# A change to a kernel

A Trainium2 kernel in raw Bass. Each change is traced through the code before it is run; then its result is given, and at the end why.

## The inputs

From the reference program:

~~~python
D_MODEL = 2048
BATCH = 1
SEQ = 1024
DEPTH = 1
DEC_BATCH = 8
DEC_SEQ = 1
PAST_LEN = 256
PAGE_SIZE = 128
SSM_WIDTH = D_MODEL // 2
SSM_GROUP_SIZE = 16
SSM_GROUPS = SSM_WIDTH // SSM_GROUP_SIZE
SSM_STATE = 64
DT_MIN = 1e-3
DT_MAX = 1e-1
SB_HEAD_DIM = 128
SB_WIDTH = D_MODEL // 2
SB_HEADS = SB_WIDTH // SB_HEAD_DIM
SB_SCALE = 1.0 / math.sqrt(SB_HEAD_DIM)
SB_BIAS_LO = -7.0
SB_BIAS_HI = -5.0
Q_BLOCK = 128
RMS_EPS = 1e-6
SPLITS = (SSM_WIDTH, 2 * SSM_WIDTH, 2 * SSM_WIDTH + SB_WIDTH, 2 * SSM_WIDTH + 2 * SB_WIDTH,
          2 * SSM_WIDTH + 3 * SB_WIDTH, 2 * SSM_WIDTH + 4 * SB_WIDTH,
          2 * SSM_WIDTH + 4 * SB_WIDTH + D_MODEL)
N_IN = 2 * SSM_WIDTH + 4 * SB_WIDTH + 2 * D_MODEL
kernel_name = 'hybrid_s5_stickbreaking_gated_step'
~~~

The reference program's inputs, by name, type and shape:

~~~text
x_prompt: float32 [1, 1024, 2048]
x_sample: float32 [8, 1, 2048]
cache_k: float32 [1, 20, 128, 8, 128]
cache_v: float32 [1, 20, 128, 8, 128]
state_ssm_re: float32 [1, 8, 64, 64]
state_ssm_im: float32 [1, 8, 64, 64]
page_table: int32 [8, 2]
norm_g: float32 [1, 2048]
w_in: float32 [1, 2048, 10240]
ssm_A_re: float32 [1, 64, 64]
ssm_A_im: float32 [1, 64, 64]
ssm_log_dt: float32 [1, 64]
ssm_B_re: float32 [1, 64, 64, 16]
ssm_B_im: float32 [1, 64, 64, 16]
ssm_C_re: float32 [1, 64, 16, 64]
ssm_C_im: float32 [1, 64, 16, 64]
ssm_D: float32 [1, 1024]
glu_w: float32 [1, 1024, 1024]
glu_b: float32 [1, 1024]
sb_bias: float32 [1, 8]
w_branch_a: float32 [1, 1024, 2048]
w_branch_b: float32 [1, 1024, 2048]
w_out: float32 [1, 2048, 2048]
norm_f: float32 [2048]
~~~

## The kernel

This version passes the check below. Parts that the changes do not touch are left out, as marked.

~~~python
import math
import numpy as np
import concourse.bass as bass
from concourse import mybir
F32 = mybir.dt.float32
F32R = mybir.dt.float32r
I32 = mybir.dt.int32
ALU = mybir.AluOpType
ACT = mybir.ActivationFunctionType
AX = mybir.AxisListType
P = 128
D_MODEL, SEQ, NEW = 2048, 1024, 8
TOK = SEQ + NEW
WIDTH = D_MODEL // 2
HEADS, HEAD = 8, 128
GROUPS, GC, STATE = 64, 16, 64
N_PAGES, PAGE = 2, 128
KT = D_MODEL // P
CK = 8
FT = WIDTH // P
NB = 3
NC = TOK // NB
CH = 8
NCH = SEQ // CH
HG = 4
EPS = 1e-6
# ... lines 27 to 33 stand in the diff
DVE_A = 176
PRIMED = 1
TILES = 10
CHUNKS = 2 * TILES
PTS = 8 * TILES
U, Q, K, V, ZB, ZA, GB0, GB1, GA0, GA1 = range(TILES)
def weight_column(tile, i):
    at = {U: 0, ZA: 1, Q: 2, K: 3, V: 4, ZB: 5}
    if tile in at:
        return at[tile] * WIDTH + i * P
    base = 6 * WIDTH + (D_MODEL if tile in (GB0, GB1) else 0)
    return base + i * 2 * P + (P if tile in (GA1, GB1) else 0)
class Carve:
    def __init__(self, buf):
        self.buf, self.at = buf, 0
    def take(self, cols, parts=P):
        a = self.buf[0:parts, self.at:self.at + cols]
        self.at += cols
        assert self.at <= WORK, self.at
        return a
class Chain:
    def __init__(self, eng, sem, base=0):
        self.eng, self.sem, self.base, self.n = eng, sem, base, 0
    def __call__(self, *instructions):
        for ins in instructions:
            self.n += 1
            ins.then_inc(self.sem, 1)
        self.eng.wait_ge(self.sem, self.base + self.n)
def build(stack, nc, x_prompt, x_sample, cache_k, cache_v, st_re, st_im, page_table, norm_g, w_in, A_re, A_im, log_dt,
          B_re, B_im, C_re, C_im, Dw, glu_w, glu_b, sb_bias, w_a, w_b, w_out, norm_f,
          y_prompt, y_sample, k_prompt, v_prompt, k_sample, v_sample, re_prompt, im_prompt, re_sample, im_sample):
    def sb(name, shape, dt=F32):
        return nc.alloc_sbuf_tensor(name, shape, dt)
    def sem(name):
        return nc.alloc_semaphore(name)
    def dram(name, shape):
        return nc.dram_tensor(name, shape, F32, kind="Internal").ap()
    x_at = (nc.sbuf_base + 31) // 32 * 32
    XH = sb("x_high", [P, KT, TOK], F32R)
    xl_at = (nc.sbuf_base + 31) // 32 * 32
    XL = sb("x_low", [P, KT, TOK], F32R)
    raw = [sb(f"w_raw{b}", [P, CK, P]) for b in range(2)]
    hi = [sb("w_high0", [P, CK, P], F32R)]
    hi1_at = (nc.sbuf_base + 31) // 32 * 32
    hi.append(sb("w_high1", [P, CK, P], F32R))
# ... lines 79 to 84 left out
    work = sb("work", [P, WORK])
    ident = sb("ident", [P, P])
# ... lines 87 to 103 left out
    B0 = sb("first_inputs", [P, P])[:, :]
    pages = sb("pages", [1, NEW * N_PAGES], I32)
    acc = [nc.alloc_psum_tensor(f"acc{s}", [P, NB, 512], F32) for s in range(2)]
    side = nc.alloc_psum_tensor("side", [P, 2, 512], F32)
# ... lines 108 to 147 left out
    M1 = m_flat[:, 0:512].rearrange("p (g q) -> p g q", g=HG)
    M2 = m_flat[:, 512:1024].rearrange("p (g q) -> p g q", g=HG)
    Kt = m_flat[0:GC, 0:HG * 15 * GC].rearrange("p (g q) -> p g q", g=HG)
    T1, T2 = m_flat[:, 0:512], m_flat[:, 512:1024]
    N1 = c.take(HG * 9 * GC).rearrange("p (g q) -> p g q", g=HG)
    N2 = c.take(HG * 9 * GC).rearrange("p (g q) -> p g q", g=HG)
# ... lines 154 to 164 left out
    Bc, Bm = c.take(HG * GC), c.take(HG * GC)
# ... lines 166 to 172 left out
    B0T = c.take(P)
# ... lines 174 to 189 left out
    gb = [c.take(TOK) for _ in range(2)]
    Zs = c.take(2 * 64)
    rows_o = stage[0][0:NEW, 0:WIDTH]
    one_hot = stage[1][:, 2 * P:4 * P]
    select = nc.alloc_sbuf_tensor_at("row_select", [P, 2 * P], F32R, offset=stage_at + TOK * 4)
    ozs = c.take(HEADS * NEW)
    ysum = gb[0]
    c = Carve(work)
    kv = [c.take(2 * WIDTH) for _ in range(2)]
    qbc = [c.take(WIDTH) for _ in range(2)]
    sz = [c.take(TOK) for _ in range(2)]
    ga = sz
    SLOT, USE = (0, 1, 2, 3, 0, 1, 2, 0), (1, 1, 1, 1, 2, 2, 2, 3)
    SLOT_AT = (0, 2 * WIDTH, 4 * WIDTH, FT * TOK)
    values = [work[:, a:a + 2 * WIDTH] for a in SLOT_AT]
    split_v = nc.alloc_sbuf_tensor_at("values_split", [P, FT * TOK + 2 * WIDTH], F32R, offset=work_at)
    values_lo = [split_v[:, a:a + WIDTH] for a in SLOT_AT]
    values_hi = [split_v[:, a + WIDTH:a + 2 * WIDTH] for a in SLOT_AT]
    c = Carve(gb[1])
    s_z, s_l, s_r = c.take(256, 64), c.take(256, 64), c.take(256, 64)
    c = Carve(work)
    h = c.take(B1 * D_MODEL).rearrange("p (b n) -> p b n", b=B1)
    h2 = over_xh[:, :, EARLY:EARLY + B2 * P].rearrange("p f (b n) -> p f b n", b=B2)
    h8 = over_xl[0:NEW, :, EARLY + P:EARLY + 2 * P]
    nf, junk = over_xl[:, :, EARLY:EARLY + P], over_xl[:, :, EARLY + P:EARLY + 2 * P]
    fresh = EARLY + B2 * P
    split_xl = nc.alloc_sbuf_tensor_at("split_over_x_low", [P, KT, TOK], F32R, offset=xl_at)
    raw4 = [r[:, :, :] for r in raw] + [over_xh[:, CK * n:CK * n + CK, fresh:fresh + P] for n in range(2)]
    hi4 = [b[:, :, :] for b in hi] + [split_xl[:, CK * n:CK * n + CK, fresh:fresh + P] for n in range(2)]
    lo4 = [b[:, :, :] for b in lo] + [split_xl[:, CK * n:CK * n + CK, fresh - P:fresh] for n in range(2)]
    hi4f = [b[:, :, :].bitcast(F32) for b in hi] + [b.bitcast(F32) for b in hi4[2:4]]
    raw_loaded = [sem("raw_loaded0"), sem("raw_loaded1")]
    hi_ready, lo_ready, chunk_used = sem("hi_ready"), sem("lo_ready"), sem("chunk_used")
    stage_ready = [sem("stage_ready0"), sem("stage_ready1")]
    stage_sent = [sem("stage_sent0"), sem("stage_sent1")]
    den_ready, consts_in = sem("den_ready"), sem("consts_in")
    act_chain, pool_consts, br_a, br_b, h_rstd = [sem(s) for s in
        ("act_chain", "pool_consts", "branch_a_used", "branch_b_used", "h_rstd")]
    g_in_rows, xs_in = sem("norm_g_rows_in"), sem("x_new_in")
    pre_mm, xs_sq, xs_hi = sem("prologue_mm"), sem("x_new_squares"), sem("x_new_high")
    gcol_ready = sem("norm_g_col_ready")
    squared, var_ready, std_ready, x_scaled_v, x_tr, x_hi, x_lo = [sem(s) for s in
        ("squares", "variance", "std", "x_scaled_v", "x_transposed", "x_hi", "x_lo")]
    dve_chain, pool_chain = sem("dve_chain"), sem("pool_chain")
    dt_in, par_in, par_mm = sem("log_dt_in"), sem("param_in"), sem("param_transposed")
# ... lines 235 to 240 stand in the diff
        ("s5_u_sent", "s5_ug_in", "s5_yj_sent", "s5_yj_in", "s5_pq_mm", "s5_v_ready", "s5_y_mm",
         "s5_yj_ready", "s5_fin_ready", "s5_p_copied", "s5_scanned", "s5_swapped_in")]
    hn_ready, ys_mm, ys_ready, yt_mm, yt_ready, y_sent, st_sent = [sem(s) for s in
        ("s5_hn_ready", "s5_ys_mm", "s5_ys_ready", "s5_yt_mm", "s5_yt_ready", "s5_y_sent", "s5_state_sent")]
    at_in, v_tr, vtok_ready, k_tr, ktok_ready, new_tr, new_ready, kv_sent = [sem(s) for s in
        ("attn_in", "v_tr", "vtok_ready", "k_tr", "ktok_ready", "new_tr", "new_ready", "kv_sent")]
    sc_mm, z_ready, lr_ready, l_ready, arg_ready, w_ready, w_tr, wt_ready, pv_mm, oz_ready, oz_sent, szb_ready = [sem(s) for s in
        ("score_mm", "z_ready", "lr_ready", "log_ready", "arg_ready", "w_ready", "w_tr", "wt_ready", "pv_mm", "oz_ready",
         "oz_sent", "szb_ready")]
    xa_ready, xb_ready = sem("act_hi_ready"), sem("act_lo_ready")
    tile_in = [sem(f"tile_in{t}") for t in range(FT)]
    y_gelu = sem("y_gelu")
    sz_in, y2_ready = [sem("sz_in0"), sem("sz_in1")], sem("y2_ready")
    pg_in, pg_k, pg_v, q_in = sem("pages_in"), [sem("page_k0"), sem("page_k1")], [sem("page_v0"), sem("page_v1")], [sem("q_in0"), sem("q_in1")]
    zs_part, zs_tr, sarg_ready, sl_ready, sw_ready, sw_tr, swt_ready, spv_mm, ozs_ready = [sem(s) for s in
        ("zs_part", "zs_tr", "sarg_ready", "slog_ready", "sw_ready", "sw_tr", "swt_ready",
         "spv_mm", "ozs_ready")]
    g_in = [sem("gates_in0"), sem("gates_in1")]
    m_in_s = [sem("products_in0"), sem("products_in1")]
    ga_sent = [sem("products_sent0"), sem("products_sent1")]
    o_used = sem("o_slots_used")
    nf_in, h_norm, y_out, new_res = [sem(s) for s in ("norm_f_in", "h_norm", "y_out", "new_residual")]
    x_res = [sem(f"x_res{q}") for q in range(4)]
    raw_more = [sem("raw_loaded2"), sem("raw_loaded3")]
    h_final, h_last = sem("rows_final_dve"), sem("rows_final_act")
    o_ready, o_tr, o_added = [[sem(f"{n}{s}") for s in range(2)] for n in ("out_evacuated", "out_transposed", "out_added")]
    osm_tr = sem("out_new_tr")
    glu_n, br_n = sem("glu_gate"), sem("merged_ready")
    v_weighed, v_sum, v_hi, v_lo = sem("values_weighed"), sem("values_summed"), sem("values_high"), sem("values_low")
    pg_v2, pg_v3 = sem("page_v2"), sem("page_v3")
    GLU0 = FT * CHUNKS
    BR0 = GLU0 + FT
    BRB = BR0 + KT
    OUT0 = BR0 + 2 * KT
    HI_M = 3 * FT + 1
    STORE = (12, 14, 16, 18, 20)
    block = stack.enter_context(nc.Block())
    rawf = [r[:, :, :] for r in raw]
    xres_v = x_prompt[0]
    def f32(ap):
        return ap.bitcast(F32)
    def chunk_of(cn, last):
        if cn < CHUNKS - 4 or not last:
            return cn // 2, cn % 2
        return ((GA0, 0), (GA1, 0), (GA0, 1), (GA1, 1))[cn - (CHUNKS - 4)]
# ... lines 286 to 294 left out
    def _(sp):
# ... lines 296 to 344 left out
        def phase_a(i, last):
# ... lines 346 to 384 left out
            def s5_seeds(hf):
                g0 = i * (2 * HG) + hf * HG
                for dst, src in ((N1, t_n[0]), (N2, t_n[1])):
                    sp.dma_start(dst[:, :, 0:GC], src[:, bass.ds(g0 * GC, HG * GC)].rearrange("p (g c) -> p g c", g=HG)).then_inc(n_in, 16)
            def u_groups():
# ... lines 390 to 393 left out
                rows = t_u.rearrange("(g c) (t j) -> t c g j", c=GC, t=CH)
                for tau in range(CH):
                    sp.dma_start(Ug[tau * GC:(tau + 1) * GC], rows[CH - 1 - tau][:, :, 0:NCH]).then_inc(ug_in, 16)
                us_rows = t_us.rearrange("(f g c) b -> g c f b", f=2, g=HG)
                for g in range(HG):
                    sp.dma_start(us_diag[g * 2 * GC:g * 2 * GC + GC, :, g * NEW:(g + 1) * NEW], us_rows[g]).then_inc(ug_in, 16)
            def y_rows(hf):
                sp.wait_ge(yj_ready, i * 2 + hf + 1)
                rows = t_yj.rearrange("(g c) (t j) -> t c g j", c=GC, t=CH)
                for t in range(CH):
                    sp.dma_start(rows[t][:, hf * HG:(hf + 1) * HG],
                                 xy[t * GC:(t + 1) * GC, hf * 512:(hf + 1) * 512].rearrange("p (g j) -> p g j", g=HG)).then_inc(yj_sent, 16)
# ... lines 406 to 408 left out
            def toeplitz(hf):
                sp.wait_ge(kt_ready, i * 2 + hf + 1)
                sp.wait_ge(kt_pad, i * 2 + hf + 1)
                for tau in range(CH):
                    sp.dma_start(Toep[tau * GC:(tau + 1) * GC], Kt[:, :, tau * GC:(tau + CH) * GC]).then_inc(toep_in, 16)
# ... lines 414 to 686 left out
    def _(act):
# ... lines 688 to 705 left out
        nc.scalar.copy(gcol[:, :], side[:, 1, 0:KT]).then_inc(gcol_ready, 1)
# ... lines 707 to 715 left out
        nc.scalar.copy(XH[:, :, SEQ:TOK], snorm.rearrange("p (b f) -> p f b", f=KT)).then_inc(xs_hi, 1)
# ... lines 717 to 729 left out
        nc.scalar.copy(hi[0][:, :, :], raw[0][:, :, :]).then_inc(hi_ready, 1)
# ... lines 731 to 736 left out
        nc.scalar.copy(S_in.rearrange("p (g b) -> p g b", b=NEW), acc[0][:, 0, :].rearrange("p (b g) -> p g b", b=NEW)).then_inc(s_seed_ready, 1)
        for n in range(KT + 3, KT + 5):
            x_high(n)
        nc.scalar.copy(C_in[0:64].rearrange("p (a n) -> p a n", a=2), side[0:64, :, :]).then_inc(seed_ready, 1)
        for n in range(KT + 5, 2 * KT):
            x_high(n)
        def evacuate(i, t, late=False):
            act.wait_ge(chunk_used, i * CHUNKS + (CHUNKS - 1 if late else 2 * (t + 1)) + PRIMED)
            if t == U:
                act.wait_ge(s5_in, i * 192 + 96)
                nc.scalar.copy(uT.rearrange("p (t b j) -> p b j t", t=CH, b=NB), acc_v(0).rearrange("p b (j t) -> p b j t", t=CH))
                nc.scalar.copy(u_new, acc[0][:, NB - 1, NC - NEW:NC]).then_inc(u_ready, 1)
                return
            if t == ZB:
                act.wait_ge(at_in, i * 48 + 48 + PRIMED)
                nc.scalar.activation(tok3(szb), acc_v(t % 2), ACT.Silu)
                nc.scalar.activation(szb_s[:, bass.ds(i, 1), :], acc[t % 2][:, NB - 1:NB, NC - NEW:NC], ACT.Silu).then_inc(szb_ready, 1)
                return
            s, m = stage_of(t)
            if t == GB0:
                act.wait_ge(at_in, i * 48 + 48 + PRIMED)
            else:
                act.wait_ge(stage_sent[s], i * (48, 64)[s] + (32 if t == GA0 else 16 * m) + PRIMED)
            if t in (Q, K, V):
                nc.scalar.copy(tok3(stage[s][:, :]), acc_v(t % 2)).then_inc(stage_ready[s], 1)
            else:
                nc.scalar.activation(tok3(stage[s][:, :]), acc_v(t % 2), ACT.Silu if t == ZA else ACT.Sigmoid).then_inc(stage_ready[s], 1)
        def split_hi(b, loaded, used):
            act.wait_ge(raw_loaded[b], loaded)
            act.wait_ge(chunk_used, used + PRIMED)
            nc.scalar.copy(hi[b][:, :, :], raw[b][:, :, :]).then_inc(hi_ready, 1)
        def y_high(t):
            act.wait_ge(tile_in[t], 32)
            nc.scalar.copy(XH[:, t, :], f32(XL[:, t, :])).then_inc(xa_ready, 1)
        def phase_a(i, last):
            for p in range(PTS):
                if p % 4 == 0:
                    cn = p // 4 + 1
                    split_hi(cn % 2, i * (CHUNKS * 8) + 16 * (cn // 2) + 16, i * CHUNKS + cn - 1)
                if p % 8 == 0 and 0 < p < 72 and p // 8 - 1 != ZB:
                    evacuate(i, p // 8 - 1)
                if p == (76 if last else 72):
                    evacuate(i, GA0, last)
                if last:
                    for t in range(1, FT):
                        if p == Y_AT[t]:
                            y_high(t)
                if p == ZB_AT:
                    evacuate(i, ZB)
# ... lines 786 to 796 stand in the diff
                        nc.scalar.copy(fo, side[0:HG, 1, 0:P]).then_inc(fin_ready, 1)
                        nc.scalar.copy(xy[:, hf * 512:(hf + 1) * 512], side[:, 0, :]).then_inc(yj_ready, 1)
                    if p == YS[hf]:
                        act.wait_ge(ys_mm, 2 * i + hf + 1)
                        if hf == 1:
                            act.wait_ge(st_sent, i * 320 + 160 + PRIMED)
                        nc.scalar.copy(ysT[:, hf * 64:(hf + 1) * 64], side[0:NEW, 1, 0:64])
                        nc.scalar.copy(SO, side[0:HG * NEW, 0, 0:P]).then_inc(ys_ready, 1)
                if p == YT + 1:
                    act.wait_ge(yt_ready, 2 * i + 2)
                    nc.scalar.activation(xy, xy, ACT.Gelu).then_inc(y_gelu, 1)
                if p == VT:
                    act.wait_ge(v_tr, i + 1)
                    nc.scalar.copy(vtok, side_flat).then_inc(vtok_ready, 1)
                if p == NTR:
                    act.wait_ge(new_tr, i + 1)
                    nc.scalar.copy(smp, side[0:NEW, 0, 0:3 * P]).then_inc(new_ready, 1)
                for qb in range(8):
                    w = P * (qb + 1)
                    if p == EXP[qb]:
                        act.wait_ge(arg_ready, 8 * i + qb + 1 + PRIMED)
                        nc.scalar.activation(zb[qb % 2][:, 0:w], zb[qb % 2][:, 0:w], ACT.Exp).then_inc(w_ready, 1)
                    if p == WT[qb]:
                        act.wait_ge(w_tr, 8 * i + qb + 1)
                        nc.scalar.copy(wT[:, 0:w], side_flat[:, 0:w]).then_inc(wt_ready, 1)
                if last and p == EXP[6]:
                    y_high(0)
                for qb in range(8):
                    w = P * (qb + 1)
                    if p == SC[qb]:
                        act.wait_ge(lr_ready, 8 * i + qb + 1)
                        nc.scalar.activation(lk[:, 0:w], lk[:, 0:w], ACT.Exp).then_inc(act_chain, 1)
                        act.wait_ge(act_chain, 8 * i + qb + 1)
                        nc.scalar.activation(lk[:, 0:w], lk[:, 0:w], ACT.Ln, bias=1.0).then_inc(l_ready, 1)
            evacuate(i, GA1)
        with act.Fori(0, FT - 1) as i:
            phase_a(i, False)
        phase_a(FT - 1, True)
        for f in range(FT):
            split_hi((f + 1) % 2, 16 * ((GLU0 + f + 1) // 2 + 1), GLU0 + f)
            act.wait_ge(chunk_used, GLU0 + f + 1 + PRIMED)
            if f < 2:
                act.wait_ge(stage_sent[f], FT * (48, 64)[f] + PRIMED)
            else:
                act.wait_ge(xb_ready, FT + f - 1)
            nc.scalar.activation(tok3(stage[f % 2][:, :]), acc_v(f % 2), ACT.Sigmoid, bias=glub[:, f:f + 1]).then_inc(glu_n, 1)
            act.wait_ge(y2_ready, f + 1)
            nc.scalar.copy(XH[:, FT + f, :], stage[f % 2][:, :]).then_inc(xa_ready, 1)
        def branch_hi(n):
            split_hi((n + 1) % 2, 16 * ((BR0 + n + 1) // 2 + 1), BR0 + n)
        def o_high(t):
            act.wait_ge(tile_in[t], 48)
            nc.scalar.copy(XH[:, t, 0:SEQ], f32(XL[:, t, 0:SEQ])).then_inc(xa_ready, 1)
        def weigh_second_page(b):
            act.wait_ge((pg_v + [pg_v2, pg_v3])[SLOT[b]], 32 * USE[b])
            for hd in range(HEADS):
                page = values[SLOT[b]][:, WIDTH + hd * HEAD:WIDTH + (hd + 1) * HEAD]
                w = 64 + b * HEADS + hd
                last_op = nc.scalar.mul(page, page, Zs[:, w:w + 1])
            last_op.then_inc(v_weighed, 1)
        def values_high(b):
            act.wait_ge(v_sum, b + 1)
            nc.scalar.copy(values_hi[SLOT[b]], values[SLOT[b]][:, 0:WIDTH]).then_inc(v_hi, 1)
        for n in range(KT):
# ... lines 861 to 868 left out
            if n == 11:
                act.wait_ge(sw_tr, 1)
                nc.scalar.copy(Zs, side[:, 0, 0:N_PAGES * 64]).then_inc(swt_ready, 1)
# ... lines 872 to 888 left out
            if n == KT - 1:
                act.wait_ge(spv_mm, NEW)
                nc.scalar.copy(rows_o.rearrange("p (a n) -> p a n", a=2), side[0:NEW, :, :]).then_inc(swt_ready, 1)
                act.wait_ge(ozs_ready, 1)
                nc.scalar.copy(XH[:, 0:HEADS, SEQ:TOK], ozs.rearrange("p (t b) -> p t b", b=NEW)).then_inc(xa_ready, 1)
        def merged_hi(t):
            act.wait_ge(br_n, t + 1)
            if t < FT:
                nc.scalar.copy(XH[:, FT + t, :], stage[t % 2][:, :]).then_inc(xa_ready, 1)
            else:
                if t < KT - 1:
                    act.wait_ge(o_used, t - FT + 1)
                nc.scalar.copy(XH[:, t - FT, :], M[t - FT]).then_inc(xa_ready, 1)
# ... lines 902 to 912 left out
        def last_hi(m):
# ... lines 914 to 918 left out
            nc.scalar.copy(hi4[m % 4], raw4[m % 4]).then_inc(hi_ready, 1)
        def evacuate_out(half, j, s):
            act.wait_ge(chunk_used, j * 4 + (OUT0 + 32 * half + 2 * s + 2) + PRIMED)
            act.wait_ge(o_tr[s], j + 8 * half + PRIMED)
            if half == 0:
                nc.scalar.copy(outs_new[:, bass.ds(j * 2 + s, 1), :], acc[s][:, 1, LATE - NEW:LATE].unsqueeze(1))
                nc.scalar.copy(stage[s][:, 0:2 * LATE].rearrange("p (a n) -> p a n", a=2), acc[s][:, 0:2, 0:LATE]).then_inc(o_ready[s], 1)
            else:
                nc.scalar.copy(stage[s][:, 0:EARLY], acc[s][:, 0, 0:EARLY]).then_inc(o_ready[s], 1)
# ... lines 928 to 969 left out
    def _(pool):
        nc.gpsimd.memset(zero1[:, :], 0.0).then_inc(pool_chain, 1)
        nc.gpsimd.memset(ident[:, :], 0.0).then_inc(pool_chain, 1)
# ... lines 973 to 976 left out
        nc.gpsimd.affine_select(out=ident[:, :], in_=ident[:, :], compare_op=ALU.not_equal, fill=1.0, base=0,
# ... lines 978 to 1044 left out
                step(G.tensor_tensor(rho, sr_, sr_, ALU.mult))
                sc_, ss_, sr_ = er, ei, rho
                if _ < 2:
                    step(G.tensor_copy(T[8], er))
                    step(G.tensor_copy(T[9], ei))
                    step(G.tensor_copy(T[10], rho))
                    sc_, ss_, sr_ = T[8], T[9], T[10]
        pool.wait_ge(den_ready, 1)
        decay()
        pool.wait_ge(den_ready, 2)
        sine_cosine()
        transition()
        input_weight()
        powers()
        step(G.tensor_scalar(ei[64:128], ei[64:128], -1.0, None, ALU.mult))
        table_steps = 3 + step.n
        PER = 2 * POOL_HALF
        with pool.Fori(0, FT) as i:
            for hf in range(2):
                step = Chain(pool, pool_chain, i * PER + (table_steps + hf * POOL_HALF))
                pool.wait_ge(s5_in, i * 192 + 96 * (hf + 1))
                if hf == 0:
                    pool.wait_ge(oz_ready, 8 * i + PRIMED)
                else:
                    pool.wait_ge(y_mm, 2 * i + 1)
                pwv = pw.rearrange("p (a g) -> p a g", a=12)
                step(nc.gpsimd.tensor_copy(pwv[:, 0:7, :], tab[:, :, bass.ds(i * (2 * HG) + hf * HG, HG)]))
                step(nc.gpsimd.tensor_tensor(Bm[64:128, :], zero1[64:128, :].broadcast_to([64, HG * GC]), Bm[64:128, :], ALU.subtract))
                def wide(a, n):
                    return pwv[:, a, :].unsqueeze(2).broadcast_to([P, HG, n])
                def cmul(o1, o2, x1, x2, cr, ci, n, sign, done=None):
                    t = [q[:, 0:HG * n].rearrange("p (g n) -> p g n", g=HG) for q in PT]
                    step(nc.gpsimd.tensor_tensor(t[0], x1, wide(cr, n), ALU.mult),
                         nc.gpsimd.tensor_tensor(t[1], x2, wide(ci, n), ALU.mult),
                         nc.gpsimd.tensor_tensor(t[2], x2, wide(cr, n), ALU.mult),
                         nc.gpsimd.tensor_tensor(t[3], x1, wide(ci, n), ALU.mult))
                    first, second = (ALU.subtract, ALU.add) if sign > 0 else (ALU.add, ALU.subtract)
                    if done is None:
                        step(nc.gpsimd.tensor_tensor(o1, t[0], t[1], first),
                             nc.gpsimd.tensor_tensor(o2, t[2], t[3], second))
                    else:
                        step(nc.gpsimd.tensor_tensor(o1, t[0], t[1], first))
                        nc.gpsimd.tensor_tensor(o2, t[2], t[3], second).then_inc(done, 1)
                        pool.wait_ge(done, 2 * i + hf + 1)
                def square(cr, ci, dr, di):
# ... lines 1090 to 1097 stand in the diff
                cmul(M1[:, :, 0:GC], M2[:, :, 0:GC], BcX, BmX, 2, 3, GC, 1)
                for n, cr, ci in doubled:
                    w = n * GC
                    cmul(M1[:, :, w:2 * w], M2[:, :, w:2 * w], M1[:, :, 0:w], M2[:, :, 0:w], cr, ci, w, 1,
                         m_ready if n == 4 else None)
                    if n == 1:
                        square(0, 1, 4, 5)
                    if n == 2:
                        square(4, 5, 10, 11)
                pool.wait_ge(n_in, i * 64 + 32 * (hf + 1))
                for n, cr, ci in doubled:
                    w = n * GC
                    cmul(N1[:, :, w:2 * w], N2[:, :, w:2 * w], N1[:, :, 0:w], N2[:, :, 0:w], cr, ci, w, -1)
                cmul(N1[:, :, 8 * GC:9 * GC], N2[:, :, 8 * GC:9 * GC], N1[:, :, 4 * GC:5 * GC], N2[:, :, 4 * GC:5 * GC], 10, 11, GC, -1,
                     n_ready)
                if hf == 1:
                    pool.wait_ge(hn_ready, 2 * i + 1)
                tA = [q[:, 0:HG * NEW].rearrange("p (g b) -> p g b", g=HG) for q in PT]
                step(nc.gpsimd.tensor_tensor(tA[0], h12[:, 0], wide(0, NEW), ALU.mult),
                     nc.gpsimd.tensor_tensor(tA[1], h12[:, 1], wide(1, NEW), ALU.mult))
                nc.gpsimd.tensor_tensor(hA, tA[0], tA[1], ALU.subtract).then_inc(ha_ready, 1)
                pool.wait_ge(ha_ready, 2 * i + hf + 1)
                assert step.n == POOL_HALF, step.n
    @block.vector
    def _(dve):
        V = nc.vector
        step = Chain(dve, dve_chain)
        for s in (oz_ready, arg_ready, o_added[0], o_added[1]):
            dve.sem_inc(s, PRIMED)
        def rsqrt(var, std, out, w, ch):
            ch(V.reciprocal(out, std))
            ch(V.tensor_tensor(w, out, out, ALU.mult))
            ch(V.tensor_tensor(w, w, var, ALU.mult))
            ch(V.tensor_scalar(w, w, -0.5, 1.5, ALU.mult, ALU.add))
            ch(V.tensor_tensor(out, out, w, ALU.mult))
        dt = T[2]
        Ar, Ai = T[0], T[1]
        Y, na, ra = T[5], T[25], T[17]
        em1, ex = T[10], T[11]
        hh, q_, sn, cs = T[12:16]
        cm1 = T[16]
        ar, ai, wr, wi, er, ei, rho = T[17:24]
        mr, t0, t1 = T[4:7]
        den, part = T[24], T[26]
        def exp_parts(x, n, r, p, s):
# ... lines 1143 to 1221 left out
            x_low(n)
        for n in range(KT + 3, 2 * KT):
            x_low(n)
        dve.wait_ge(consts_in, 16 * (3 + NEW))
        base = step.n
        def y_low(t):
            dve.wait_ge(xa_ready, t + 1)
            V.tensor_tensor(XL[:, t, :], f32(XL[:, t, :]), f32(XH[:, t, :]), ALU.subtract).then_inc(xb_ready, 1)
        def turning(i, hf, ch, powers):
            if 0 in powers:
                ch(V.tensor_copy(turn[:, 0:3, :], tab[:, 4:7, bass.ds(i * (2 * HG) + hf * HG, HG)]),
                   V.memset(Er[:, :, 0:1], 1.0), V.memset(Ei[:, :, 0:1], 0.0))
            er, ei, sq, both = turn[:, 0, :], turn[:, 1, :], turn[:, 3:5, :], turn[:, 5, :]
            for k in powers:
                w = 1 << k
                cr, ci = [turn[:, a, :].unsqueeze(2).broadcast_to([P, HG, w]) for a in range(2)]
                x1, x2 = Er[:, :, 0:w], Ei[:, :, 0:w]
                t = [q[:, 0:HG * w].rearrange("p (g n) -> p g n", g=HG) for q in TT]
                ch(V.tensor_tensor(t[0], x1, cr, ALU.mult), V.tensor_tensor(t[1], x2, ci, ALU.mult),
                   V.tensor_tensor(t[2], x2, cr, ALU.mult), V.tensor_tensor(t[3], x1, ci, ALU.mult))
                ch(V.tensor_tensor(Er[:, :, w:2 * w], t[0], t[1], ALU.subtract),
                   V.tensor_tensor(Ei[:, :, w:2 * w], t[2], t[3], ALU.add))
                if k < 6:
                    ch(V.tensor_tensor(sq[:, 0, :], er, er, ALU.mult), V.tensor_tensor(sq[:, 1, :], ei, ei, ALU.mult),
                       V.tensor_tensor(both, er, ei, ALU.mult))
                    ch(V.tensor_tensor(er, sq[:, 0, :], sq[:, 1, :], ALU.subtract), V.tensor_tensor(ei, both, both, ALU.add))
        def phase_a(i, last):
            ch = Chain(dve, dve_chain, i * DVE_A + base)
            for p in range(PTS):
                if p % 4 == 0:
                    cn = p // 4 + 1
                    split_lo(cn % 2, i * CHUNKS + cn + 1)
                if last:
                    for t in range(FT):
                        if p == Y_AT[t]:
                            y_low(t)
                for hf in range(2):
                    if p == TURN[hf]:
                        dve.wait_ge(m_ready, 1)
                        dve.wait_ge(s5_in, i * 192 + 96)
                        if hf == 1:
                            dve.wait_ge(y_mm, 2 * i + 1)
                        turning(i, hf, ch, range(5))
                    if p == TURN[hf] + 4:
                        turning(i, hf, ch, range(5, 7))
                    if p == KM[hf]:
                        dve.wait_ge(k_mm, 2 * i + hf + 1)
                        V.memset(Kt[:, :, 0:7 * GC], 0.0).then_inc(kt_pad, 1)
                    if p == PQ[hf]:
                        dve.wait_ge(pq_mm, 2 * i + hf + 1)
                        dve.wait_ge(ha_ready, 2 * i + hf + 1)
                        dve.wait_ge(toep_in, (i * 2 + (hf + 1)) * (16 * CH))
                        e_r = Er.rearrange("p g j -> p (g j)")
                        V.tensor_copy(T2, side[:, 0, :]).then_inc(p_copied, 1)
                        ch(V.tensor_tensor(T1, side[:, 0, :], e_r, ALU.mult))
                    if p == SCAN[hf]:
                        dve.wait_ge(swap_in, i * 128 + (64 * hf + 32))
                        ch(V.tensor_tensor(swapped_p, swapped_p, Ei.rearrange("p g j -> p (g j)"), ALU.mult))
                        ch(V.tensor_tensor(T1, T1, swapped_p, ALU.add))
                        for g in range(HG):
                            last_op = V.tensor_tensor_scan(T2[:, g * NCH:(g + 1) * NCH],
                                                        turn[:, 2, g:g + 1].broadcast_to([P, NCH]),
                                                        T1[:, g * NCH:(g + 1) * NCH], 0.0, ALU.mult, ALU.add)
                        last_op.then_inc(t_ready, 1)
                        dve.wait_ge(t_ready, 2 * i + hf + 1)
                        V.memset(V1[:, :, 0:1], 0.0)
                        ch(V.tensor_tensor(V1[:, :, 1:NCH + 1], Er, T2.rearrange("p (g j) -> p g j", g=HG), ALU.mult))
                    if p == ROT[hf]:
                        dve.wait_ge(swap_in, i * 128 + (64 * hf + 64))
                        tsg = swapped_t.rearrange("p (g j) -> p g j", g=HG)
                        ch(V.tensor_tensor(tsg, tsg, Ei, ALU.mult))
                        V.tensor_tensor(V1[:, :, 1:NCH + 1], V1[:, :, 1:NCH + 1], tsg, ALU.subtract).then_inc(v_ready, 1)
                    if p == YM[hf]:
                        dve.wait_ge(fin_ready, 2 * i + hf + 1)
                        V.tensor_tensor(hn, hA, side[:, 1, 256:256 + HG * NEW].rearrange("p (g b) -> p g b", g=HG), ALU.add).then_inc(hn_ready, 1)
                if p == YT:
                    dve.wait_ge(yt_mm, i + 1)
                    V.scalar_tensor_tensor(xy[:, SEQ:TOK], u_off[:, :, NCH], dcol[:, bass.ds(i, 1)], side[:, 0, 0:NEW], ALU.mult, ALU.add).then_inc(yt_ready, 1)
                    dve.wait_ge(yj_in, i * 16 + 16)
                    V.scalar_tensor_tensor(xy[:, 0:SEQ].rearrange("p (j t) -> p t j", t=CH), u_off[:, :, 0:NCH], dcol[:, bass.ds(i, 1)],
                                           y_off, ALU.mult, ALU.add).then_inc(yt_ready, 1)
                if p == KTR:
                    dve.wait_ge(k_tr, i + 1)
                    V.tensor_copy(ktok, side_flat).then_inc(ktok_ready, 1)
                for qb in range(8):
                    if p == PV[qb]:
                        if qb == 0:
                            dve.wait_ge(szb_ready, i + 1)
                        dve.wait_ge(pv_mm, 8 * i + qb + 1)
                        qs = szb[:, qb * P:(qb + 1) * P]
                        V.tensor_tensor(qs, qs, side[:, 0, 0:P], ALU.mult).then_inc(oz_ready, 1)
                for qb in range(8):
                    w = P * (qb + 1)
                    if p == ST[qb]:
# ... lines 1316 to 1369 left out
        for n in range(KT):
# ... lines 1371 to 1398 left out
            if n == KT - 1:
                dve.wait_ge(zs_tr, 2)
                last_op = V.tensor_tensor(ozs.rearrange("p (h b) -> p h b", h=HEADS),
                                          side[:, 0, 0:HEADS * NEW].rearrange("p (h b) -> p h b", h=HEADS), szb_s[:, :, :], ALU.mult)
                last_op.then_inc(ozs_ready, 1)
# ... lines 1404 to 1530 left out
    def _(pe):
        mm, tr = nc.tensor.matmul, nc.tensor.transpose
# ... lines 1533 to 1538 left out
        tr(side[:, 1, 0:KT], grow, ident[0:KT, 0:KT]).then_inc(pre_mm, 1)
        pe.wait_ge(xs_in, 16)
        tr(acc[1][:, 2, 0:P], xs, ident[:, :]).then_inc(pre_mm, 1)
# ... lines 1542 to 1545 left out
        for n in range(2):
            a_, o = A_rows[:, 64 * n:64 * n + 64], P + 64 * n
            one(side[0:64, 1, o:o + 64], a_, ident[0:64, 0:64])
            last = one(side[64:128, 1, o:o + 64], a_, ident[0:64, 0:64])
        last.then_inc(par_mm, 1)
        def x_transposes(n):
# ... lines 1552 to 1555 left out
            for b in range(4):
                if k == 0:
                    pe.wait_ge(x_scaled_v, 4 * half + b + 1)
                last = tr(x_bank(n)[:, b * P:(b + 1) * P], x_block(4 * half + b)[:, k, :], ident[:, :])
            last.then_inc(x_tr, 1)
        ALL = [(a, a * NC, NC) for a in range(NB)]
# ... lines 1562 to 1569 left out
        def first_tile():
# ... lines 1571 to 1574 left out
            for k in range(FT):
                last = tr(side_flat[:, k * P:(k + 1) * P], C_rows[:, k, :], ident[:, :])
            last.then_inc(par_mm, 1)
            for k in range(4):
                last = tr(acc[0][:, 0, k * P:(k + 1) * P], S_rows[:, k, :], ident[:, :])
# ... lines 1580 to 1583 left out
            split_ready(1)
            pe.wait_ge(s_seed_ready, 1)
            for k in range(CK):
                last_op = products(0, k, k, 0, ALL[0:1], k == 0, False)
                x_transposes(KT + 6 + k)
            for n in range(KT + 6 + CK, 2 * KT):
                x_transposes(n)
            pe.wait_ge(x_lo, 2 * KT)
            for k in range(CK):
                last_op = products(0, k, k, 0, ALL[1:], k == 0, False)
            last_op.then_inc(chunk_used, 1)
            split_ready(2)
            for k in range(CK):
                last_op = products(1, k, CK + k, 0, ALL, False, k == CK - 1)
            last_op.then_inc(chunk_used, 1)
        def acc_free(i, t):
            if t in (0, 1):
                pe.wait_ge(stage_ready[t], i * 4 + PRIMED)
                if t == 1:
                    pe.wait_ge(seed_ready, 2)
            elif t - 2 == U:
                pe.wait_ge(u_ready, i + 1)
            elif t - 2 == ZB:
                pe.wait_ge(szb_ready, i + 1)
            else:
                s, m = stage_of(t - 2)
                pe.wait_ge(stage_ready[s], i * 4 + m + 1 + PRIMED)
        def phase_a(i, last, steps):
            for p in steps:
                cn = p // 4
                t, half = chunk_of(cn, last)
                if p % 4 == 0:
                    if half == 0:
                        acc_free(i, t)
                    split_ready(i * CHUNKS + cn + 1)
                for kk in (2 * (p % 4), 2 * (p % 4) + 1):
                    k = half * CK + kk
                    last_op = products(cn % 2, kk, k, t % 2, ALL, k == 0, k == KT - 1)
                if p % 4 == 3:
                    last_op.then_inc(chunk_used, 1)
                for hf in range(2):
                    if p == BT[hf]:
                        pe.wait_ge(m_ready, 2 * i + hf + 1)
                        if hf == 0:
                            pe.wait_ge(oz_ready, 8 * i + PRIMED)
# ... lines 1629 to 1642 stand in the diff
                            pe.wait_ge(ug_in, i * 192 + 192)
                        for g in range(HG):
                            last_op = one(side[:, 0, g * P:(g + 1) * P], B1T[:, g, :], Ug[:, HG * hf + g, :])
# ... lines 1646 to 1651 stand in the diff
                            mm(out, Toep[:, g, :], Ug[:, HG * hf + g, :], start=True, stop=False)
                            mm(out, N1[:, g, GC:9 * GC], V1[:, g, 0:NCH], start=False, stop=True)
                        tr(side[0:HG, 1, 0:P], V1[:, :, NCH], ident[:, :])
                        one(side[:, 1, 256:256 + HG * NEW], B0T, us_diag[:, hf, :]).then_inc(y_mm, 1)
                    if p == YS[hf]:
                        pe.wait_ge(hn_ready, 2 * i + hf + 1)
                        pe.wait_ge(yj_ready, 2 * i + hf + 1)
                        for g in range(HG):
                            one(side[0:NEW, 1, g * GC:(g + 1) * GC], hn[:, g, :], N1[:, g, 0:GC])
                        tr(side[0:HG * NEW, 0, 0:P], hn_flat, ident[:, :]).then_inc(ys_mm, 1)
                if p == YN:
                    pe.wait_ge(ys_ready, 2 * i + 2)
                    one(side[:, 0, 0:NEW], ysT, ident[0:NEW, 0:NEW]).then_inc(yt_mm, 1)
                if p == VT:
                    pe.wait_ge(at_in, i * 48 + 48 + PRIMED)
                    pe.wait_ge(yt_ready, 2 * i + 2)
                    for kb in range(8):
                        last_op = tr(side_flat[:, kb * P:(kb + 1) * P], vT[:, kb * P:(kb + 1) * P], ident[:, :])
                    last_op.then_inc(v_tr, 1)
                if p == KTR:
                    pe.wait_ge(z_ready, 8 * i + 4)
                    for kb in range(8):
                        last_op = tr(side_flat[:, kb * P:(kb + 1) * P], kT[:, kb * P:(kb + 1) * P], ident[:, :])
                    last_op.then_inc(k_tr, 1)
                if p == NTR:
                    pe.wait_ge(vtok_ready, i + 1)
                    for n, src in enumerate((qT, kT, vT)):
                        last_op = tr(side[0:NEW, 0, n * P:(n + 1) * P], src[:, SEQ:TOK], ident[:, :])
                    last_op.then_inc(new_tr, 1)
                for qb in range(8):
                    if p == WT[qb]:
                        pe.wait_ge(w_ready, 8 * i + qb + 1)
                        if qb == 2:
                            pe.wait_ge(ktok_ready, i + 1)
                        elif qb < 7:
                            pe.wait_ge(z_ready, 8 * i + qb + 2)
                        else:
                            pe.wait_ge(oz_ready, 8 * i + 7 + PRIMED)
                        for kb in range(qb + 1):
                            last_op = tr(side_flat[:, kb * P:(kb + 1) * P], zb[qb % 2][:, kb * P:(kb + 1) * P], ident[:, :])
                        last_op.then_inc(w_tr, 1)
                    if p == PV[qb]:
                        pe.wait_ge(wt_ready, 8 * i + qb + 1)
                        for kb in range(qb + 1):
                            last_op = mm(side[:, 0, 0:P], vtok[:, kb * P:(kb + 1) * P], wT[:, kb * P:(kb + 1) * P], start=kb == 0, stop=kb == qb)
                        last_op.then_inc(pv_mm, 1)
                for qb in range(8):
                    w = P * (qb + 1)
                    if p == SC[qb]:
# ... lines 1701 to 1706 left out
                        for a in range(0, w, 512):
                            e = min(a + 512, w)
                            last_op = one(side_flat[:, a:e], qT[:, qb * P:(qb + 1) * P], kT[:, a:e])
                        last_op.then_inc(sc_mm, 1)
# ... lines 1711 to 1725 left out
        def decode_scores():
            pe.wait_ge(zs_part, NEW)
            for n in range(N_PAGES):
                last = tr(side[0:64, 0, n * P:(n + 1) * P], Zs[:, n * 64:(n + 1) * 64], ident[:, :])
            last.then_inc(zs_tr, 1)
        def decode_weights():
            pe.wait_ge(sw_ready, 1)
            for n in range(N_PAGES):
                last = tr(side[:, 0, n * 64:(n + 1) * 64], s_z[:, n * P:(n + 1) * P], ident[0:64, 0:64])
# ... lines 1735 to 1743 left out
        def decode_rows():
            pe.wait_ge(swt_ready, 2)
            for hd in range(HEADS):
                last = tr(side[:, 0, hd * NEW:(hd + 1) * NEW], rows_o[:, hd * HEAD:(hd + 1) * HEAD], ident[0:NEW, 0:NEW])
# ... lines 1748 to 1793 left out
        def turn(half, j, s):
            pe.wait_ge(o_ready[s], j + (8 * half + 1) + PRIMED)
            pe.wait_ge(o_added[s], j + 8 * half + PRIMED)
            for blk in range(B2 if half else 4):
                last = tr(side[:, s, blk * P:(blk + 1) * P], stage[s][:, blk * P:(blk + 1) * P], ident[:, :])
            if half == 0:
                last = tr(acc[s][:, 2, 0:P], stage[s][:, 4 * P:5 * P], ident[:, :])
# ... lines 1801 to 1831 left out
        for f in range(KT):
            last = tr(acc[f // 8][0:NEW, 1 + f // 4 % 2, f % 4 * P:(f % 4 + 1) * P], outs_new[:, f, :], ident[:, :])
# ... lines 1834 to 1859 left out
~~~

## The check

Each version is built for the chip and then run in the instruction-level simulator with its race detector on. The run must end, and the outputs must be finite and agree with the reference within bounds. A version can fail by a data race, a semaphore race, a deadlock, NaN or inf, wrong values, a read of memory that it has not written, or a refusal by the build. The simulator fills memory that was never written with NaN and refuses most reads of bytes that still belong to an earlier tile.

## Change 1, to the kernel above

~~~diff
--- before.py
+++ after.py
@@ -27,7 +27,7 @@
 SCALE = 1.0 / math.sqrt(HEAD)
 NEG = -1e30
 WORK = 10656
-POOL_HALF = 62
+POOL_HALF = 60
 B1, B2 = 5, 3
 EARLY = B2 * P
 LATE = (TOK - EARLY) // 2
@@ -235,6 +235,7 @@
     u_ready = sem("u_ready")
     s5_in, seed_in, seed_ready, s_seed_ready, seed_out, m_ready, n_ready, n_in, ha_ready = [sem(s) for s in
         ("s5_in", "seed_in", "seed_ready", "state_seed_ready", "seed_out", "s5_m_ready", "s5_n_ready", "s5_n_in", "s5_ha_ready")]
+    b0_ready, b0_mm, b0t_ready = sem("s5_b0_ready"), sem("s5_b0_mm"), sem("s5_b0t_ready")
     b_mm, bt_ready, k_mm, kt_ready, kt_pad, toep_in = [sem(s) for s in
         ("s5_b_mm", "s5_bt_ready", "s5_k_mm", "s5_kt_ready", "s5_kt_pad", "s5_toep_in")]
     u_sent, ug_in, yj_sent, yj_in, pq_mm, v_ready, y_mm, yj_ready, fin_ready, p_copied, t_ready, swap_in = [sem(s) for s in
@@ -786,11 +787,14 @@
                 for hf in range(2):
                     if p == BT[hf]:
                         act.wait_ge(b_mm, 2 * i + hf + 1)
-                        nc.scalar.copy(B0T, side[:, 1, 0:P])
                         nc.scalar.copy(B1T, side[:, 0, :].rearrange("p (g s) -> p g s", g=HG)).then_inc(bt_ready, 1)
+                        nc.scalar.copy(B0.rearrange("p (g c) -> p g c", g=HG), M1[:, :, 0:2 * GC]).then_inc(b0_ready, 1)
                     if p == KM[hf]:
                         act.wait_ge(k_mm, 2 * i + hf + 1)
+                        act.wait_ge(b0_ready, 2 * i + hf + 1)
                         nc.scalar.copy(Kt[:, :, 7 * GC:15 * GC], side[0:GC, 0, :].rearrange("p (g q) -> p g q", g=HG)).then_inc(kt_ready, 1)
+                        act.wait_ge(b0_mm, 2 * i + hf + 1)
+                        nc.scalar.copy(B0T, side[:, 1, 0:P]).then_inc(b0t_ready, 1)
                     if p == YM[hf]:
                         act.wait_ge(y_mm, 2 * i + hf + 1)
                         act.wait_ge(st_sent, i * 320 + 160 * hf + PRIMED)
@@ -1090,8 +1094,7 @@
                     a, b = pwv[:, cr, :], pwv[:, ci, :]
                     step(nc.gpsimd.tensor_tensor(pwv[:, 7, :], a, a, ALU.mult),
                          nc.gpsimd.tensor_tensor(pwv[:, 8, :], b, b, ALU.mult),
-                         nc.gpsimd.tensor_tensor(pwv[:, 9, :], a, b, ALU.mult),
-                         nc.gpsimd.tensor_copy(B0.rearrange("p (g c) -> p g c", g=HG), M1[:, :, 0:2 * GC]))
+                         nc.gpsimd.tensor_tensor(pwv[:, 9, :], a, b, ALU.mult))
                     step(nc.gpsimd.tensor_tensor(pwv[:, dr, :], pwv[:, 7, :], pwv[:, 8, :], ALU.subtract),
                          nc.gpsimd.tensor_tensor(pwv[:, di, :], pwv[:, 9, :], pwv[:, 9, :], ALU.add))
                 doubled = ((1, 0, 1), (2, 4, 5), (4, 10, 11))
@@ -1629,14 +1632,16 @@
                         else:
                             pe.wait_ge(ys_ready, 2 * i + 1)
                         for g in range(HG):
-                            tr(side[:, 0, g * P:(g + 1) * P], M1[:, g, :], ident[:, :])
-                        tr(side[:, 1, 0:P], B0, ident[:, :]).then_inc(b_mm, 1)
+                            last_op = tr(side[:, 0, g * P:(g + 1) * P], M1[:, g, :], ident[:, :])
+                        last_op.then_inc(b_mm, 1)
                     if p == KM[hf]:
                         pe.wait_ge(n_ready, 2 * i + hf + 1)
                         pe.wait_ge(bt_ready, 2 * i + hf + 1)
                         for g in range(HG):
                             last_op = one(side[:, 0, g * P:(g + 1) * P], M1[:, g, :], N1[:, g, 0:CH * GC])
                         last_op.then_inc(k_mm, 1)
+                        pe.wait_ge(b0_ready, 2 * i + hf + 1)
+                        tr(side[:, 1, 0:P], B0, ident[:, :]).then_inc(b0_mm, 1)
                     if p == PQ[hf]:
                         pe.wait_ge(kt_ready, 2 * i + hf + 1)
                         if hf == 0:
@@ -1646,6 +1651,7 @@
                         last_op.then_inc(pq_mm, 1)
                     if p == YM[hf]:
                         pe.wait_ge(v_ready, 2 * i + hf + 1)
+                        pe.wait_ge(b0t_ready, 2 * i + hf + 1)
                         pe.wait_ge(toep_in, (i * 2 + (hf + 1)) * (16 * CH))
                         for g in range(HG):
                             out = side[:, 0, g * P:(g + 1) * P]
~~~

### Trace

1. The diff in order.
- `POOL_HALF` goes 62 to 60; it feeds `PER`, the bases of the Pool `Chain`, and the closing assert.
- New semaphores `b0_ready, b0_mm, b0t_ready`.
- Act, BT: the B0T copy leaves; a copy `M1[:, :, 0:2 * GC]` into `B0` is added, incrementing `b0_ready`.
- Act, KM: wait on `b0_ready` before the Kt copy; afterwards wait on `b0_mm` and copy `side[:, 1, 0:P]` into `B0T`, incrementing `b0t_ready`.
- Pool `square`: the B0 copy is removed.
- PE, BT: the B0 transpose is removed and `b_mm` moves to the last M1 transpose.
- PE, KM: after `k_mm`, wait on `b0_ready` and transpose B0 into bank 1 of `side`, incrementing `b0_mm`.
- PE, YM: wait on `b0t_ready`.

2. Does `assert step.n == POOL_HALF` hold? Counted per half: the tab copy and Bm negation give 2. The first M `cmul` gives 4+2 = 6, so 8. The M doublings give 6, 6 and, with `done`, 4+1 = 5, so 25. Two squares of 3+2 give 10, so 35. N doublings give 18, so 53. The last N `cmul` with `done` gives 5, so 58. The two `tA` products give 60. The assert closes, and bases `table_steps + hf*60` and `i*120` follow.

3. Who writes B0 before its reads? Act at BT waits `b_mm >= 2*i+hf+1`. That increment comes from PE transposes of M1, which follow `pe.wait_ge(m_ready, 2 * i + hf + 1)`. `m_ready` fires on the n == 4 doubling of M, after columns 0:2*GC were final. So the M1 data is ready. Shapes: [P, 4, 32] onto 128 columns viewed as (g c), g=4. All SBUF fp32 on ScalarE, legal.

4. B0 write after read: for i=0, hf=0 `b0_ready` becomes 1; PE transposes and `b0_mm` becomes 1; Act waits for 1 at KM[0], before the BT[1] copy. Middle trip i=3, hf=1: values 8, 8. Last i=7, hf=1: 16, 16. Each wait has one incrementing engine and an exact running count, so no semaphore ambiguity is visible.

5. Bank 1 of `side`: who else touches it when the transpose arrives at KM? PE has already passed the BT guards, `oz_ready` for hf=0 and `ys_ready` for hf=1. The latter covers Act's bank 1 reads, and through `hn_ready` DVE's read at 256. Nothing printed uses bank 1 between BT and KM for S5. Meanwhile Act may be reading bank 0 into Kt. The Trainium skill's PSUM page puts the collision at one bank and quadrant, so different banks are clean. At YM, PE overwrites bank 1 (`tr(side[0:HG, 1, 0:P] ...)`) only after `b0t_ready`, hence after Act's read. Bank 0 at PQ is guarded by `kt_ready` as printed.

6. B0T: the previous reader is `one(side[:, 1, 256:...], B0T, ...)`, ending in `y_mm`, which Act waits for at YM before reaching the next KM. Its new reader waits `b0t_ready`. Closed.

7. M1 gained a late reader. Who overwrites M1? `Kt` is `m_flat[0:GC, 0:960]`, and M1 is `m_flat[:, 0:512]`.
- Act's Kt copy: behind its own `b0_ready` wait.
- DVE T1/T2 at PQ: behind `pq_mm`, behind `kt_ready`, behind that wait.
- Pool's next half: hf=1 waits `y_mm`, which is behind `b0t_ready`; hf=0 of the next trip waits `oz_ready`, later still.
- DVE at KM: `V.memset(Kt[:, :, 0:7 * GC], 0.0)` after `k_mm` only. This one needs more.

8. The memset covers, on partitions 0 to 15, columns 0–111, 240–351, 480–591 and 720–831. The Act copy reads M1 columns 0–31, 128–159, 256–287 and 384–415. Columns 0–31 and 256–287 overlap. `k_mm` follows `bt_ready`, but the B0 copy comes after `bt_ready` on Act, and PE's `b0_ready` wait comes after `k_mm`. So `k_mm` alone does not order the copy before the memset. Is there another edge?

9. DVE calls `split_lo(cn % 2, i * CHUNKS + cn + 1)` at every p divisible by 4, before its KM block. The split's body is left out, but the low part needs the high part, and the argument equals the running count of `hi_ready`: one for the prologue chunk, then one per `split_hi`, so chunk cn of trip i is number i*20+cn+1. Act's `split_hi` for the same cn stands at the same p. If a multiple of 4 lies in (BT, KM], that hi increment comes after the B0 copy in Act's queue. ScalarE is strict FIFO in the Trainium skill's TensorE page; that names queue order. That a later increment also covers an earlier unsignalled op on Act is used in passing code: the `uT` copy carries no increment and only `u_new` raises `u_ready`. Then DVE is ordered behind the B0 read.

10. The values of BT and KM are left out. Between them Pool must run, after `m_ready`, three N doublings and the final `cmul`: 18+6 Pool instructions in nine groups, each waited for before the next. PE steps are two k-tiles of products over three banks. A gap of at least four steps is natural, and any gap of four contains a multiple of 4. A shorter gap can still contain one. If none lies there, the memset and the copy are unordered, a data race.

11. Deadlock: Act at BT needs only `b_mm`. PE at KM needs `n_ready`, `bt_ready`, `b0_ready`, all raised by work before Act's KM. Act at KM then needs `k_mm` and `b0_mm`, and PE issues both without waiting for Act in between. PE at YM needs `b0t_ready`, which Act raises at KM, before its YM wait on `y_mm`. Pool no longer touches B0 and waits for nothing new. No cycle.

12. Values: the M1 columns copied are those Pool copied after the n == 1 and n == 2 doublings, unchanged by n == 4, which writes columns 4*GC on. B0T thus carries the same data to the same matmul. The transpose into bank 1 interrupts no accumulation, since no accumulation is open in bank 1 of `side` at KM.

13. Weighing: counts, semaphores, banks and values close. The riskiest new access is Act's read of M1 against DVE's Kt memset. It is closed by the `split_lo` wait at a multiple of 4 between BT and KM, on unprinted step numbers. A pass is the likelier forecast, with a data race as the alternative.

Verdict before the run: it passes the check (chance of passing: 70 in 100).

### Result

The version failed with a data race.

~~~text
RaceCondition: Single-core race (core 0)
WRITE(work) without proper synchronization with prior op READ(work) which is Activation instruction #60, but this WRITE is only synchronized with Activation instructions through #59.
Prior Instruction I-1835 : ACT TensorCopy out=[dt.float32@first_inputs_set:[[128, 128], [1, 128]]] in=[dt.float32@work_set+3088:[[10656, 128], [128, 4], [1, 32]]]  update:S[s5_b0_ready]++1
Current Instruction I-3821 : DVE Memset wait:S[s5_k_mm]>=R[DVE_tmp_3818] out=[dt.float32@work_set+3088:[[10656, 16], [240, 4], [1, 112]]] mode=Const constant=0  update:S[s5_kt_pad]++1
~~~

## Trying a fix

Steps 7 to 10 found this overlap. READ #60 is the Activation copy into `B0` (`s5_b0_ready`); the WRITE is the DVE memset of `Kt`, ordered through #59 only by `s5_k_mm`. The memset needs its own wait on `b0_ready`; `split_lo` evidently supplies none.

~~~diff
--- before.py
+++ after.py
@@ -1270,4 +1270,5 @@
                     if p == KM[hf]:
                         dve.wait_ge(k_mm, 2 * i + hf + 1)
+                        dve.wait_ge(b0_ready, 2 * i + hf + 1)
                         V.memset(Kt[:, :, 0:7 * GC], 0.0).then_inc(kt_pad, 1)
                     if p == PQ[hf]:
~~~

`b0_ready` rises once per half, on Activation alone, so the count 2 * i + hf + 1 names exactly the copy that reads `M1`. That copy needs only `b_mm`, so the new DVE wait closes no cycle. The later `T1` and `T2` writes and the Pool rewrite of `M1` already follow the copy through `kt_ready` and `y_mm`. The remaining risk is a left-out user of bank 1 of `side`, or a second race hidden by this one. Chance of passing: 88 in 100.

The patched version passed the check.

The run confirms that the memset and the `B0` copy are now ordered and that no second fault was hidden; it was not run on a chip. The patch cures the fault. It adds one wait on DVE, and the copy stays on ScalarE. No other printed place needs the same wait. The cause's remark on `split_lo` touches a left-out body and rests on the first run's message.

## Why change 1 failed

The rule, from the message, is that one engine's write must be ordered after another engine's earlier read of the same bytes has completed, through the read's own increment or something later that implies it, not only after an instruction queued before that read. The Trainium skill's page "Trainium Architecture — The Big Picture" says engines run in parallel and unsynced concurrent access is a real hazard, so zeros could reach `B0` on a chip if the copy ran late; not run there.

Before the change Pool's copy stood in `square`, completed by its `step`, ahead of the N products and `n_ready`, which PE awaits before `k_mm`.

The trace in hindsight. Steps 7 and 8 reached the exact pair and said that `k_mm` alone does not order it. Step 9 then looked for another edge in `split_lo(cn % 2, i * CHUNKS + cn + 1)`, and step 10 took a gap of at least four steps to be natural. Neither `BT`, `KM` nor the body of `split_lo` is printed, so the edge was a guess; the run shows that it did not order this pair. The diff itself adds `act.wait_ge(b0_ready, ...)` before Act's own write of `Kt`, which shows that the new read was a danger to writers of `Kt`, while the memset got no such wait. So step 13's statement that the access "is closed by the `split_lo` wait" was false, and it should have forecast the data race.

Step 10 counts Pool's work correctly: three N doublings of six and a last `cmul` of six are 24 instructions in nine groups, and both squares come before `m_ready`. But that work does not fix the distance between `BT` and `KM`, because PE can simply wait for `n_ready` at KM, so the figure proves nothing about the gap. Step 11 says that PE issues `k_mm` and `b0_mm` without waiting for Act in between, which is false: `pe.wait_ge(b0_ready, 2 * i + hf + 1)` stands between them. Act raises that count at BT, before its KM waits, so there is still no cycle. The patched version passed with the one explicit wait that step 8 showed to be missing.

To carry over. When a read of a buffer moves to another engine and later in time, find every write to any alias of those bytes that has to come after the read, and require that what each writer waits for is raised after the moved read completes. An edge that depends on unprinted step numbers is not shown to close such a pair.
